# A change to a kernel

A Trainium2 kernel in raw Bass. Each change is traced through the code before it is run; then its result is given, and at the end why.

## The inputs

From the reference program:

~~~python
D_MODEL = 1024
BATCH = 1
SEQ = 256
DEPTH = 1
CHUNK = 64
HGRN_HEADS = 4
HGRN_DK = 128
HGRN_DV = 128
HGRN_WIDTH = HGRN_HEADS * HGRN_DK
HGRN_VWIDTH = HGRN_HEADS * HGRN_DV
HGRN_BLOCK = 16
HGRN_F_MIN = 1e-30
MLA_HEADS = 4
MLA_Q_RANK = 256
MLA_KV_RANK = 128
MLA_NOPE = 128
MLA_ROPE = 64
MLA_V = 128
MLA_QK = MLA_NOPE + MLA_ROPE
ROPE_THETA = 10000.0
Q_BLOCK = 128
MASK_VALUE = -1e30
S5_GROUPS = 32
S5_GROUP_CH = 16
S5_STATE = 64
S5_WIDTH = S5_GROUPS * S5_GROUP_CH
S5_DT_MIN = 0.001
S5_DT_MAX = 0.1
LRU_WIDTH = 512
LRU_BLOCKS = 8
LRU_BLOCK_W = LRU_WIDTH // LRU_BLOCKS
LRU_CONV = 4
LRU_C = 8.0
N_BRANCH = 4
BRANCH_WIDTH = 512
N_EXPERTS = 32
TOP_K = 4
EXPERT_FF = 1024
SWIGLU_ALPHA = 1.702
SWIGLU_LIMIT = 7.0
EXPERT_BLOCK = 256
DEEPNORM_ALPHA = (2.0 * DEPTH) ** 0.25
DEEPNORM_BETA = (8.0 * DEPTH) ** -0.25
LN_EPS = 1e-5
RMS_EPS = 1e-6
D_IN = sum(IN_SPLITS)
IN_OFFSETS = tuple(int(v) for v in np.cumsum(IN_SPLITS)[:-1])
~~~

The reference program's inputs, by name, type and shape:

~~~text
x: float32 [1, 256, 1024]
positions: int32 [1, 256]
w_in: float32 [1, 1024, 8128]
b_gate: float32 [1, 4, 1024]
hgrn_lb_logits: float32 [1, 512]
hgrn_norm_w: float32 [1, 512]
mla_q_norm_w: float32 [1, 256]
mla_wq_b: float32 [1, 256, 768]
mla_kv_norm_w: float32 [1, 128]
mla_wkv_b: float32 [1, 128, 1024]
s5_a_re: float32 [1, 32, 64]
s5_a_im: float32 [1, 32, 64]
s5_log_dt: float32 [1, 32]
s5_b_re: float32 [1, 32, 64, 16]
s5_b_im: float32 [1, 32, 64, 16]
s5_c_re: float32 [1, 32, 16, 64]
s5_c_im: float32 [1, 32, 16, 64]
s5_d: float32 [1, 32, 16]
s5_w_glu: float32 [1, 512, 512]
s5_b_glu: float32 [1, 512]
lru_conv_w: float32 [1, 4, 512]
lru_conv_b: float32 [1, 512]
lru_wa: float32 [1, 8, 64, 64]
lru_ba: float32 [1, 512]
lru_wx: float32 [1, 8, 64, 64]
lru_bx: float32 [1, 512]
lru_a_param: float32 [1, 512]
w_branch: float32 [1, 4, 512, 1024]
w_out: float32 [1, 1024, 1024]
ln1_w: float32 [1, 1024]
ln1_b: float32 [1, 1024]
ln2_w: float32 [1, 1024]
ln2_b: float32 [1, 1024]
router_w: float32 [1, 1024, 32]
router_b: float32 [1, 32]
moe_w1: float32 [1, 32, 1024, 2048]
moe_b1: float32 [1, 32, 2048]
moe_w2: float32 [1, 32, 1024, 1024]
moe_b2: float32 [1, 32, 1024]
~~~

## The kernel

This version passes the check below. Parts that the changes do not touch are left out, as marked.

~~~python
from contextlib import ExitStack
import numpy as np
import concourse.bass as bass
from concourse import mybir
ALU = mybir.AluOpType
ACT = mybir.ActivationFunctionType
F32 = mybir.dt.float32
I32 = mybir.dt.int32
U32 = mybir.dt.uint32
X = mybir.AxisListType.X
P = 128
SEQ = 256
D = 1024
KD = D // P
# ... lines 15 to 28 left out
NE = 32
TOPK = 4
FF = 1024
CAP = 64
NITEM = SEQ * TOPK // CAP
ALPHA = 2.0 ** 0.25
LN_EPS, RMS_EPS = 1e-5, 1e-6
F_MIN = 1e-30
LIMIT, SWA = 7.0, 1.702
# ... lines 38 to 71 left out
NPAIR = NE // 2
def encoder_layer(nc, A, out, dbg=None):
    with ExitStack() as ctx:
# ... lines 75 to 78 left out
        banks = ctx.enter_context(nc.psum_tensor("banks", [P, 8, 512], F32))
        bank = [banks[:, i, :] for i in range(8)]
        ring = sb("ring", [P, R2S * SLOT])
        merge_gate = ring[:, R1 * SLOT:].rearrange("p (c t) -> p c t", t=SEQ)
        ident = sb("ident", [P, P])
        ones = sb("ones", [P, P])
        ones_128 = sb("ones_128", [P, P])
        ones_256 = sb("ones_256", [P, P])
        earlier = sb("earlier", [P, P])
# ... lines 88 to 92 left out
        iota = sb("iota", [P, SEQ])
        vec = sb("vec", [P, NVEC])
        small = sb("small", [P, 512])
# ... lines 96 to 100 left out
        def at(off, *shape):
            n = int(np.prod(shape))
            assert off + n <= ARENA, (off, shape, ARENA)
            v = arena[:, off:off + n]
# ... lines 105 to 171 left out
        probsT = [sq.rearrange("p a b -> p (a b)")[:, i * SEQ:(i + 1) * SEQ].rearrange("p (a b) -> p a b", a=2) for i in range(2)]
        rows = sb("rows", [P, P])
        inv_freq = sb("inv_freq", [P, 1])
        pos_i = iota_i
        x_tok = acc[:, :, :].rearrange("p (h k) t -> p h (k t)", h=2)
        m = At(0)
        h_tok = m(2, D)
        y_acc = m(2, D)
        ln_w, ln_b = m(D), m(D)
        b1_all = m(2 * FF)
        xg = m(KD, CAP)
        g1, g2, g3 = m(512), m(512), m(512)
        actT = m(4, P)
        y_pair = m(D)
        wselT = m(2, P)
        hT = xT
        sel = m(2, CAP)
# ... lines 189 to 195 stand in the diff
        wTd = m(2, P)
        rb = m(NE)
        rw = m(KD, NE)
        cmp = m(NITEM, 96)
        item_off = m(NITEM)
        item_ef = m(NITEM)
        cand = m(3, 96)
        top_i = sb("top_i", [P, 2, 8], U32)
        item_e = sb("item_e", [1, 32], I32)
        x_res = y_acc
        landed = [sem(f"landed{i}") for i in range(R2S)]
        names = """chunk_used const_ready iota_ready iota_read x_in vec_in dt_in s5_in lru_in pos_in xT_psum xT_vec xT_act vec_psum vec_ready
            dt_rows dt_exp s5_small s5_mag s5_theta s5_trig0 exp_ready prep_psum prep_evac f_ready trig_ready bu_psum bu_free x_ready x_used
            y_evac gelu_ready glu_psum glu_gate yC_ready proj_evac xc_ready gate_psum gate_act absa_ready expa_ready sp_ready
            lru_exp lru_b2 lru_sqrt yD_ready cos_req cos_ready sq_ready ss_psum norm_ready mla_psum mla_evac mla_masked
            s_psum smax_ready sexp_ready p_norm pT_psum pT_ready o_psum o_evac lbe_req lbe_ready g_ready p_ready p_used hgT_psum kT_ready bd_ready
            vx_ready u_psum u_used st_ready ho_psum ho_evac hss_psum yA_ready merge_psum merge_used merge_done xres_in ln_in h_ready
            hT_psum hT_act rw_in logit_psum rs_req rs_ready rb_in b_in b_clear topexp_req topexp_ready route_ready rank_psum wT_psum wT_ready b2_psum b2_used
            sel_ready xg_psum xg_ready expert_chunk_used gmin_ready sig_ready act_ready at_psum at_ready ypair_vec ypair_act
            wselT_psum wselT_ready comb_psum comb_used ln2_in out_ready out_sent v_chain f_chain a_chain g_chain items_ready
            """.split()
        S = {n: sem(n) for n in names}
# ... lines 218 to 256 left out
        def _(sp):
# ... lines 258 to 268 left out
            with sp.Fori(1, NE) as e:
# ... lines 270 to 274 left out
            with sp.If(n_items > 0):
                with sp.Fori(0, n_items) as j:
                    e = sp.value_load(item_e[0:1, bass.ds(j, 1)], min_val=0, max_val=NE - 1)
                    for c in range(R2S):
                        sp.wait_ge(S["expert_chunk_used"], (j + NE - 1) * R2S + c + 1)
                        sp.dma_start(expert_slot(c), expert_source(e, c)).then_inc(landed[c], 16)
            sp.wait_ge(S["out_ready"], 1)
            sp.dma_start(out[0].rearrange("(h p) n -> p h n", p=P), y_acc).then_inc(S["out_sent"], 16)
            sp.wait_ge(S["out_sent"], 16)
        @block.gpsimd
        def _(pool):
            g = [0]
            def link(ins):
                g[0] += 1
                ins.then_inc(S["g_chain"], 1)
                pool.wait_ge(S["g_chain"], g[0])
            link(nc.gpsimd.memset(ident[:, :], 0.0))
            link(nc.gpsimd.affine_select(out=ident[:, :], in_=ident[:, :], compare_op=ALU.not_equal, fill=1.0,
                                         base=0, pattern=[[-1, P]], channel_multiplier=1))
            nc.gpsimd.memset(ones[:, :], 1.0).then_inc(S["const_ready"], 1)
# ... lines 295 to 298 left out
            nc.gpsimd.iota(iota_i[:, :], pattern=[[1, SEQ]], base=0, channel_multiplier=0).then_inc(S["iota_ready"], 1)
# ... lines 300 to 311 left out
            link(nc.gpsimd.memset(earlier[:, :], 1.0))
            nc.gpsimd.affine_select(out=earlier[:, :], in_=earlier[:, :], compare_op=ALU.is_gt, fill=0.0,
                                    base=0, pattern=[[1, P]], channel_multiplier=-1).then_inc(S["const_ready"], 1)
            pool.wait_ge(S["proj_evac"], PROJ.index(("hi", 1)) + 1)
            for n in range(8):
# ... lines 317 to 319 left out
                nc.gpsimd.tensor_tensor(v_exp[n % 2], hg_v[:, half, h * P:h * P + P].unsqueeze(1).to_broadcast([P, 8, P]),
                                        blockmask[:, :].unsqueeze(2).to_broadcast([P, 8, P]), ALU.mult).then_inc(S["vx_ready"], 1)
        NCONST = 8
        @block.scalar
        def _(act):
            ac = [0]
            def link(ins):
                ac[0] += 1
                ins.then_inc(S["a_chain"], 1)
                act.wait_ge(S["a_chain"], ac[0])
# ... lines 330 to 366 left out
            for r in (1, 3):
                act.wait_ge(S["xT_psum"], r + 1)
                nc.scalar.activation(xT[:, 2 * r:2 * r + 2, :].rearrange("p a b -> p (a b)"), bank[3 + r][:, :], ACT.Copy).then_inc(S["xT_act"], 1)
            act.wait_ge(S["vec_ready"], 1)
            for i in range(2):
                b = projected(("lx", i))
                nc.scalar.activation(lx[:, 2 * i:2 * i + 2, 3:3 + SEQ], b[:, :].rearrange("p (a b) -> p a b", a=2), ACT.Copy)\
# ... lines 374 to 384 left out
            for i in range(2):
                b = projected(("su", i))
                nc.scalar.activation(su[:, 2 * i:2 * i + 2, :].rearrange("p a b -> p (a b)"), b[:, :], ACT.Copy).then_inc(S["proj_evac"], 1)
# ... lines 388 to 395 left out
            nc.scalar.activation(cq_s.rearrange("p a b -> p (a b)"), b[:, :], ACT.Copy).then_inc(S["proj_evac"], 1)
            for i in range(4):
                act.wait_ge(S["prep_psum"], i + 1)
                dst = (bT[:, 0], bT[:, 1], cT[:, 0], cT[:, 1])[i]
                nc.scalar.activation(dst.rearrange("p a b -> p (a b)"), bank[3 + i][:, :], ACT.Copy, scale=-1.0 if i == 3 else 1.0)\
# ... lines 401 to 442 left out
            nc.scalar.activation(ckv, b[:, 0:SEQ], ACT.Copy).then_inc(S["proj_evac"], 1)
            root(rst.rearrange("p a b -> p (a b)"), 1)
            for n in range(6):
# ... lines 446 to 452 left out
                nc.scalar.activation(dst, bank[(6, 7, 5, 6, 7, 5)[n]][:, :], ACT.Copy).then_inc(S["mla_evac"], 1)
# ... lines 454 to 460 left out
            for n in range(8 + 2):
# ... lines 462 to 468 left out
                if n >= 1 and n - 1 < 8:
# ... lines 470 to 472 left out
                    nc.scalar.activation(probsT[i % 2][:, 0:nk, :].rearrange("p a b -> p (a b)"), bank[5 + i % 2][:, 0:nk * P], ACT.Copy).then_inc(S["pT_ready"], 1)
                if n >= 2 and n % 2 == 1:
                    h = (n - 3) // 2
                    if h >= 0:
                        act.wait_ge(S["o_psum"], h + 1)
                        nc.scalar.activation(yT[:, 1, h, :], bank[7][:, 0:SEQ], ACT.Copy).then_inc(S["o_evac"], 1)
            act.wait_ge(S["o_evac"], 4)
            for i in range(2):
                b = projected(("hi", i))
                for half in range(2):
                    ins = nc.scalar.activation(hg_v[:, half, 256 * i:256 * i + 256], b[:, half * 256:half * 256 + 256], ACT.Copy)
# ... lines 484 to 487 left out
            for i in range(2):
                act.wait_ge(S["hgT_psum"], i + 1)
                nc.scalar.activation(hg_kT[:, 4 * i:4 * i + 4, :].rearrange("p a b -> p (a b)"), bank[4 + i][:, :], ACT.Copy).then_inc(S["kT_ready"], 1)
            for h in range(HEADS):
# ... lines 492 to 495 left out
                nc.scalar.activation(hg_o, bank[7][:, 0:SEQ], ACT.Copy).then_inc(S["ho_evac"], 1)
# ... lines 497 to 499 left out
            act.dma_start(x_res, A["x"][0].rearrange("(h p) n -> p h n", p=P)).then_inc(S["xres_in"], 16)
            act.dma_start(ln_w, A["ln1_w"].to_broadcast([P, D])).then_inc(S["ln_in"], 16)
            act.dma_start(ln_b, A["ln1_b"].to_broadcast([P, D])).then_inc(S["ln_in"], 16)
            act.dma_start(rb, A["router_b"].to_broadcast([P, NE])).then_inc(S["rb_in"], 16)
            act.dma_start(rw, A["router_w"].rearrange("(k p) n -> p k n", p=P)).then_inc(S["rw_in"], 16)
            act.wait_ge(S["b_clear"], 1)
            act.dma_start(b1_all[0:NE, :], A["moe_b1"]).then_inc(S["b_in"], 16)
            act.dma_start(b2_all[0:NE, :], A["moe_b2"]).then_inc(S["b_in"], 16)
            for half in range(2):
                root(small[:, 314:315], 6 + half)
            for r in range(4):
                act.wait_ge(S["hT_psum"], r + 1)
                nc.scalar.activation(hT[:, 2 * r:2 * r + 2, :].rearrange("p a b -> p (a b)"), bank[r][:, :], ACT.Copy).then_inc(S["hT_act"], 1)
            act.dma_start(ln_w, A["ln2_w"].to_broadcast([P, D])).then_inc(S["ln2_in"], 16)
            act.dma_start(ln_b, A["ln2_b"].to_broadcast([P, D])).then_inc(S["ln2_in"], 16)
            act.wait_ge(S["topexp_req"], 1)
            for half in range(2):
# ... lines 517 to 545 stand in the diff
        def _(pe):
            mm = nc.tensor.matmul
            st = [0]
            pj = [0]
            def chunk(c):
                i = st[0]
                assert STREAM[i] == c, (STREAM[i], c)
                st[0] += 1
                pe.wait_ge(landed[i % R1], need[c])
                shape, _ = chunk_source(c)
                return slot(i % R1, *shape)
            def proj(c):
                w = chunk(c)
                i = pj[0]
                pj[0] += 1
                if i >= 2:
                    pe.wait_ge(S["proj_evac"], i - 1)
                b = bank[i % 2]
                if c[0] == "hi":
                    for half in range(2):
                        for k in range(KD):
                            last = mm(b[:, half * CW:half * CW + CW], xT[:, k, half * P:half * P + P], w[:, k, :], start=k == 0, stop=k == KD - 1)
                elif c[0] == "ckv":
                    for k in range(KD):
                        last = mm(b[:, 0:SEQ], w[:, k, 0:P], xT[:, k, :], start=k == 0, stop=k == KD - 1)
                    pe.wait_ge(S["glu_gate"], 4)
                    for half in range(2):
                        for k in range(KD):
                            for h in range(HEADS):
                                last = mm(bank[3 + half][32 * h:32 * h + 32, SEQ:], w[:, k, P + R2 * half:P + R2 * half + R2], xT[:, k, :],
                                          start=k == 0, stop=k == KD - 1)
                else:
                    for j in range(2):
                        for k in range(KD):
                            last = mm(b[:, j * SEQ:(j + 1) * SEQ], w[:, k, j * P:j * P + P], xT[:, k, :], start=k == 0, stop=k == KD - 1)
                last.then_inc(S["chunk_used"], 1)
            def merge(br, n):
                for dh in range(2):
                    w = chunk(("wb", br, dh))
                    for j in range(2):
                        u = 4 * n + 2 * dh + j
                        if u:
                            pe.wait_ge(S["merge_used"], u)
                        for i in range(2):
                            for k in range(4):
                                last = mm(bank[2][:, i * SEQ:(i + 1) * SEQ], w[:, k, (2 * j + i) * P:(2 * j + i + 1) * P], yT[:, br, k, :],
# ... lines 592 to 595 left out
            for r in range(4):
                for kk in range(2):
                    for half in range(2):
                        k = 2 * r + kk
                        last = nc.tensor.transpose(bank[3 + r][:, kk * SEQ + half * P:kk * SEQ + half * P + P], x_tok[:, half, k * P:k * P + P], ident[:, :])
                last.then_inc(S["xT_psum"], 1)
            pe.wait_ge(S["vec_in"], 16 * 14)
            nc.tensor.transpose(bank[7][:, 0:P], rows[:, :], ident[:, :])
            pe.wait_ge(S["dt_rows"], 1)
            nc.tensor.transpose(bank[7][:, P:P + S5T], small[0:S5T, 64:192], ident[0:S5T, 0:S5T]).then_inc(S["vec_psum"], 1)
# ... lines 606 to 612 left out
            for i in range(4):
                pe.wait_ge(S["xc_ready"], i + 1)
                mm(bank[3 + i][:, 0:SEQ], wa[:, i, :], xc[:, i, :], start=True, stop=True)
                mm(bank[3 + i][:, SEQ:], wx[:, i, :], xc[:, i, :], start=True, stop=True).then_inc(S["gate_psum"], 1)
# ... lines 617 to 621 left out
            for i in range(4):
                for q in range(4):
                    src = b_exp[:, i, 4 * q:4 * q + 4, :].rearrange("p a b -> p (a b)") if i < 2 else c_exp[:, i - 2, q, :]
                    last = nc.tensor.transpose(bank[3 + i][:, q * P:q * P + P], src, ident[:, :])
# ... lines 626 to 628 left out
            def drive(h):
                if h >= 2:
                    pe.wait_ge(S["bu_free"], h - 1)
                for i in range(2):
                    for j in (2 * h, 2 * h + 1):
                        q, r = j // 4, 32 * (j % 4)
                        last = mm(bank[3 + 2 * (h % 2) + j % 2][:, i * SEQ:(i + 1) * SEQ], bT[r:r + 32, i, q, :], su[r:r + 32, q, :],
                                  start=True, stop=True, tile_position=(r, 0))
                last.then_inc(S["bu_psum"], 1)
            def read_out(h):
# ... lines 639 to 642 left out
                for i, xs in ((0, xr), (1, xi)):
                    for j in (2 * h, 2 * h + 1):
                        r = 32 * (j % 4)
                        last = mm(bank[7][r:r + 32, 0:SEQ], cT[:, i, q, r:r + 32], xs[h % 2][:, j % 2, :], start=i == 0, stop=i == 1)
# ... lines 647 to 656 left out
            for j in range(4):
                for k in range(4):
                    last = mm(bank[3 + j // 2][:, (j % 2) * SEQ:(j % 2 + 1) * SEQ], w[:, k, j * P:j * P + P], s_out[:, k, :], start=k == 0, stop=k == 3)
# ... lines 660 to 664 left out
            mm(bank[5][:, 0:SEQ], ones_256[:, :], sq[:, 0, :], start=True, stop=False)
            mm(bank[5][:, 0:SEQ], ones_256[:, :], sq[:, 1, :], start=False, stop=True)
            mm(bank[5][:, SEQ:], ones_128[:, :], sq[:, 2, :], start=True, stop=True).then_inc(S["ss_psum"], 1)
            wq = chunk(("wq", 0))
            pe.wait_ge(S["norm_ready"], 1)
            for h in range(HEADS):
                for k in range(2):
                    last = mm(bank[6 + h // 2][:, (h % 2) * SEQ:(h % 2 + 1) * SEQ], wq[:, k, h * QK:h * QK + NOPE], cq[:, k, :], start=k == 0, stop=k == 1)
                if h % 2:
                    last.then_inc(S["mla_psum"], 1)
            for half in range(2):
                for h in range(HEADS):
                    for k in range(2):
                        lo = h * QK + NOPE + R2 * half
                        last = mm(bank[3 + half][32 * h:32 * h + 32, 0:SEQ], wq[:, k, lo:lo + R2], cq[:, k, :], start=k == 0, stop=k == 1)
            last.then_inc(S["chunk_used"], 1)
            wkv = chunk(("wkv", 0))
            for h in range(HEADS):
                if h == 2:
                    pe.wait_ge(S["mla_evac"], 1)
                last = mm(bank[5 + h // 2][:, (h % 2) * SEQ:(h % 2 + 1) * SEQ], wkv[:, 0, h * 256:h * 256 + NOPE], ckv, start=True, stop=True)
# ... lines 686 to 688 left out
            for half in range(2):
                pe.wait_ge(S["mla_evac"], 2 + half)
                mm(bank[7 - 2 * half][:, :].rearrange("p (a b) -> p a b", a=HEADS), ckv[:, half * P:half * P + P], wv, start=True, stop=True)\
# ... lines 692 to 696 left out
            for n in range(8 + 2):
                if n < 8:
# ... lines 699 to 703 left out
                    mm(b[:, 0:nk], qn[:, h, qt * P:qt * P + P], kn[:, h, 0:nk], start=True, stop=False)
                    mm(b[:, 0:nk], qm1[:, h, qt * P:qt * P + P], rp1[:, 1, 0:nk], start=False, stop=False)
                    mm(b[:, 0:nk], qm2[:, h, qt * P:qt * P + P], rp2[:, 1, 0:nk], start=False, stop=True).then_inc(S["s_psum"], 1)
                if 1 <= n <= 8:
# ... lines 708 to 711 left out
                    for kt in range(i % 2 + 1):
                        last = nc.tensor.transpose(bank[5 + i % 2][:, kt * P:kt * P + P], probs[i % 2][:, kt * P:kt * P + P], ident[:, :])
                    last.then_inc(S["pT_psum"], 1)
                if n >= 2:
# ... lines 716 to 720 left out
                    for kt in range(qt + 1):
                        last = mm(bank[7][:, qt * P:qt * P + P], vv[:, kt, h * VD:h * VD + VD], probsT[i % 2][:, kt, :], start=kt == 0, stop=kt == qt)
# ... lines 723 to 730 left out
            for t in range(BLK):
                pe.wait_ge(S["p_ready"], t + 1)
                for n in range(8):
                    last = mm(bank[3][:, n * BLK + t:n * BLK + t + 1], prod[t % 2][:, 8 * n:8 * n + 8, :].rearrange("p a b -> p (a b)"), ones[:, 0:1], start=True, stop=True)
                last.then_inc(S["p_used"], 1)
            pe.wait_ge(S["g_ready"], 1)
            for n in range(8):
                last = nc.tensor.transpose(bank[4 + n // 4][:, (n % 4) * P:(n % 4 + 1) * P], grow[:, 8 * n:8 * n + 8, :].rearrange("p a b -> p (a b)"), ident[:, :])
# ... lines 739 to 744 left out
            def outputs(h):
# ... lines 746 to 748 left out
                for half in range(2):
                    lo = half * P
                    mm(bank[7][:, lo:lo + P], hg_v[:, half, h * P:h * P + P], hg_bd[:, 2 * h + half, :], start=True, stop=False)
                    for b in range(8 * half, 8 * half + 8):
                        if b:
                            last = mm(bank[7][:, b * BLK:b * BLK + BLK], state[:, b - 1, :], q_inter[:, h * SEQ + b * BLK:h * SEQ + b * BLK + BLK],
                                      start=False, stop=b % 8 == 7)
                last.then_inc(S["ho_psum"], 1)
            for h in range(HEADS):
                for half in range(2):
                    n = 2 * h + half
                    pe.wait_ge(S["vx_ready"], n + 1)
                    for i in range(2):
# ... lines 762 to 764 left out
                        mm(bank[4 + u % 3][:, :], hg_kT[:, n, :], v_exp[n % 2][:, 4 * i:4 * i + 4, :].rearrange("p a b -> p (a b)"), start=True, stop=True)\
# ... lines 766 to 768 left out
                mm(bank[3][:, 0:SEQ], ones_128[:, :], hg_sq, start=True, stop=True).then_inc(S["hss_psum"], 1)
# ... lines 770 to 772 left out
            for i in range(4):
                w = chunk(("wo", i))
                for kk in range(2):
                    k = 2 * i + kk
                    for half in range(2):
                        for dh in range(2):
                            last = mm(bank[4 + 2 * half + dh][:, :], acc[:, k, half * P:half * P + P], w[:, kk, 512 * dh:512 * dh + 512],
                                      start=k == 0, stop=k == KD - 1)
                last.then_inc(S["chunk_used"], 1)
            pe.wait_ge(S["h_ready"], 2)
            for r in range(4):
                for kk in range(2):
                    for half in range(2):
                        k = 2 * r + kk
                        last = nc.tensor.transpose(bank[r][:, kk * SEQ + half * P:kk * SEQ + half * P + P], h_tok[:, half, k * P:k * P + P], ident[:, :])
                last.then_inc(S["hT_psum"], 1)
            pe.wait_ge(S["hT_act"], 4)
            pe.wait_ge(S["rw_in"], 16)
            for half in range(2):
                for k in range(KD):
# ... lines 793 to 831 stand in the diff
                last.then_inc(S["at_psum"], 1)
                pe.wait_ge(S["at_ready"], n + 1)
                for c in range(8, 12):
                    pe.wait_ge(landed[c], (n + 1) * 16 + 16 * uses[c])
                    w = expert_slot(c)
                    for kk in range(2):
                        r = 2 * (c - 8) + kk
                        fh, j = r // 4, r % 4
# ... lines 840 to 849 stand in the diff
                for i in range(4):
                    half, dh = i // 2, i % 2
                    if i >= 2:
# ... lines 853 to 867 stand in the diff
            V = nc.vector
            vc = [0]
            base = [0]
            tail = [False]
            fc = [0]
            def link(ins):
                if tail[0]:
                    fc[0] += 1
                    ins.then_inc(S["f_chain"], 1)
                    dve.wait_ge(S["f_chain"], fc[0])
                    return
                vc[0] += 1
                ins.then_inc(S["v_chain"], 1)
                dve.wait_ge(S["v_chain"], base[0] + vc[0])
            def inverse_root(dst, src, eps, nth):
                link(V.tensor_scalar(dst, src, eps, None, ALU.add))
# ... lines 884 to 888 left out
            V.tensor_copy(iota[:, :], iota_i[:, :]).then_inc(S["iota_read"], 1)
            dve.wait_ge(S["iota_read"], 1)
            dve.wait_ge(S["dt_in"], 16)
            V.tensor_copy(small[0:S5T, 64:192].rearrange("p (a b) -> p a b", a=2), small[0:S5T, 0:2].unsqueeze(2).to_broadcast([S5T, 2, 64])).then_inc(S["dt_rows"], 1)
# ... lines 893 to 971 left out
            def wide(v):
                return v.unsqueeze(2).to_broadcast([P, 16, 16])
# ... lines 974 to 988 left out
            def phases(q):
                s, c = sinT[q % 2], cosT[q % 2]
                for j in range(4):
                    ins = V.tensor_scalar(c[:, j, :], iota[:, :], small[:, 176 + 4 * q + j:177 + 4 * q + j], MAGIC, ALU.mult, ALU.add)
# ... lines 993 to 996 left out
                for j in range(4):
                    ins = V.scalar_tensor_tensor(s[:, j, :], iota[:, :], small[:, 176 + 4 * q + j:177 + 4 * q + j], c[:, j, :], ALU.mult, ALU.subtract)
# ... lines 999 to 1002 left out
            flat = "p a b -> p (a b)"
            dve.wait_ge(S["gate_act"], 8)
            link(V.tensor_tensor(lr_i.rearrange(flat), lr_i.rearrange(flat), xc.rearrange(flat), ALU.mult))
            dve.wait_ge(S["lru_exp"], 8)
            link(V.scalar_tensor_tensor(lr_t, lx[:, :, 0:SEQ], 1.0, lr_t, ALU.add, ALU.mult))
            V.tensor_scalar(lr_t.rearrange(flat), lr_t.rearrange(flat), 0.0, None, ALU.max).then_inc(S["lru_b2"], 1)
            dve.wait_ge(S["lru_sqrt"], 1)
            dve.wait_ge(S["lru_exp"], 12)
            link(V.tensor_tensor(lr_i.rearrange(flat), lr_i.rearrange(flat), lr_t.rearrange(flat), ALU.mult))
# ... lines 1012 to 1014 left out
            V.tensor_tensor(yT[:, 3].rearrange(flat), xc.rearrange(flat), lr_g.rearrange(flat), ALU.mult).then_inc(S["yD_ready"], 1)
# ... lines 1016 to 1063 left out
            V.tensor_tensor(yT[:, 2].rearrange(flat), yT[:, 2].rearrange(flat), s_out.rearrange(flat), ALU.mult).then_inc(S["yC_ready"], 1)
            dve.wait_ge(S["yC_ready"], 1)
            link(V.tensor_copy(cq.rearrange(flat), cq_s.rearrange(flat)))
            dve.wait_ge(S["proj_evac"], PROJ.index(("ckv", 0)) + 1)
            link(V.tensor_tensor(sq[:, 0:2, :].rearrange(flat), cq.rearrange(flat), cq.rearrange(flat), ALU.mult))
            V.tensor_tensor(sq[:, 2, :], ckv, ckv, ALU.mult).then_inc(S["sq_ready"], 1)
            dve.wait_ge(S["ss_psum"], 1)
            inverse_root(rst.rearrange(flat), bank[5][:, :], RMS_EPS, 1)
# ... lines 1072 to 1077 left out
            cb = cos_p.unsqueeze(1).to_broadcast([P, 2, SEQ])
            sb_ = sin_p.unsqueeze(1).to_broadcast([P, 2, SEQ])
# ... lines 1080 to 1085 left out
            for qm, rp in ((qm1, rp1), (qm2, rp2)):
                for h in range(HEADS):
                    ins = V.tensor_scalar(qm[:, h, :], rp[:, 0, :], headmask[:, h:h + 1], None, ALU.mult)
                    if not (rp is rp2 and h == HEADS - 1):
# ... lines 1090 to 1109 left out
            def merge(br):
                for j in range(4):
# ... lines 1112 to 1117 left out
                    gate = merge_gate[:, 8 * br + 2 * j:8 * br + 2 * j + 2, :].rearrange(flat)
                    dst = acc[:, 2 * j:2 * j + 2, :].rearrange(flat)
# ... lines 1120 to 1154 left out
            for n in range(8):
                ins = V.tensor_tensor(hg_bd[:, n, :].rearrange("p (a b) -> p a b", a=8),
                                      bank[3][:, n * BLK:n * BLK + BLK].unsqueeze(1).to_broadcast([P, 8, BLK]),
                                      blockmask[:, :].unsqueeze(2).to_broadcast([P, 8, BLK]), ALU.mult)
            ins.then_inc(S["bd_ready"], 1)
            merge(1)
            for h in range(HEADS):
# ... lines 1162 to 1165 left out
                    if b % 4 == 0:
                        dve.wait_ge(S["u_psum"], u + 1)
                    ub = bank[4 + u % 3][:, (b % 4) * P:(b % 4 + 1) * P]
                    if b == 0:
                        ins = V.tensor_copy(state[:, 0, :], ub)
                    else:
                        ins = V.scalar_tensor_tensor(state[:, b, :], state[:, b - 1, :], decay[:, NBLK * h + b, :], ub, ALU.mult, ALU.add)
                    if b % 4 == 3:
                        ins.then_inc(S["u_used"], 1)
                        dve.wait_ge(S["u_used"], u + 1)
                    else:
                        link(ins)
                V.tensor_copy(small[:, 504:505], state[:, 15, 0:1]).then_inc(S["st_ready"], 1)
                dve.wait_ge(S["hss_psum"], h + 1)
                dve.wait_ge(S["ho_evac"], 2 * h + 2)
                inverse_root(hg_rs, bank[3][:, 0:SEQ], RMS_EPS, 2 + h)
                link(V.scalar_tensor_tensor(hg_rs, hg_rs, v_("hnorm", h), hg_o, ALU.mult, ALU.mult))
# ... lines 1183 to 1188 stand in the diff
                for dh in range(2):
                    link(V.bn_stats(st_[:, dh, :], src[:, half, 512 * dh:512 * dh + 512]))
                link(V.bn_aggr(small[:, 312:314], st_))
                inverse_root(small[:, 314:315], small[:, 313:314], LN_EPS, nth)
                link(V.tensor_scalar(src[:, half, :], src[:, half, :], small[:, 312:313], small[:, 314:315], ALU.subtract, ALU.mult))
                link(V.tensor_tensor(src[:, half, :], src[:, half, :], ln_w, ALU.mult))
                return V.tensor_tensor(dst[:, half, :], src[:, half, :], ln_b, ALU.add)
            dve.wait_ge(S["xres_in"], 16)
            dve.wait_ge(S["ln_in"], 32)
            dve.wait_ge(S["chunk_used"], len(STREAM))
            for half in range(2):
                for dh in range(2):
                    link(V.scalar_tensor_tensor(x_res[:, half, 512 * dh:512 * dh + 512], x_res[:, half, 512 * dh:512 * dh + 512], ALPHA,
                                                bank[4 + 2 * half + dh][:, :], ALU.mult, ALU.add))
                norm(half, h_tok, x_res, 6 + half).then_inc(S["h_ready"], 1)
            dve.wait_ge(S["h_ready"], 2)
            dve.wait_ge(S["logit_psum"], 1)
            dve.wait_ge(S["rb_in"], 16)
            for half in range(2):
                link(V.tensor_tensor(logits[:, half, :], bank[4][:, half * NE:half * NE + NE], rb, ALU.add))
                link(V.max(top[:, half, :], logits[:, half, :]))
                link(V.max_index(top_i[:, half, :], top[:, half, :], logits[:, half, :]))
                ins = V.tensor_scalar(small[:, 232 + half:233 + half], top[:, half, 0:1], -1.0, None, ALU.mult)
                if half == 0:
                    link(ins)
# ... lines 1214 to 1219 stand in the diff
            for half in range(2):
                link(V.tensor_scalar(small[:, 216 + 8 * half:220 + 8 * half], small[:, 216 + 8 * half:220 + 8 * half], small[:, 238 + half:239 + half], None, ALU.mult))
                for j in range(TOPK):
# ... lines 1223 to 1237 stand in the diff
            link(V.tensor_tensor(cand[:, 1, :], cand[:, 1, :], cand[:, 0, :], ALU.mult))
            for dst, expert_code in ((item_ef, True), (item_off, False)):
                for b in range(3):
                    link(V.tensor_scalar(code[:, :, b:b + 1], iota[:, 0:NE].unsqueeze(2), 1.0 if expert_code else 0.0,
                                         0.0 if expert_code else float(CAP * (b + 1)), ALU.mult, ALU.add))
                link(V.tensor_scalar(small[:, 340:356], iota[:, 0:NITEM], 1.0, None, ALU.add))
                link(V.tensor_tensor(cmp, cand[:, 1, :].unsqueeze(1).to_broadcast([P, NITEM, 96]),
                                     small[:, 340:356].unsqueeze(2).to_broadcast([P, NITEM, 96]), ALU.is_equal))
                link(V.tensor_tensor(cmp, cmp, cand[:, 2, :].unsqueeze(1).to_broadcast([P, NITEM, 96]), ALU.mult))
# ... lines 1247 to 1275 stand in the diff
                dve.wait_ge(S["expert_chunk_used"], n * R2S + R2S)
                V.tensor_copy(y_pair[64 * u:64 * u + 64, 512:1024], bank[4][64:128, :]).then_inc(S["ypair_vec"], 1)
            def combine(m_):
                for i in range(4):
                    half, dh = i // 2, i % 2
                    dst = y_acc[:, half, 512 * dh:512 * dh + 512]
                    dve.wait_ge(S["comb_psum"], m_ * 4 + i + 1)
# ... lines 1283 to 1290 stand in the diff
            n_items = dve.value_load(item_e[0:1, NITEM:NITEM + 1], min_val=0, max_val=NITEM)
            before = vc[0]
            with dve.If(n_items > 0):
# ... lines 1294 to 1300 stand in the diff
            tail[0] = True
            for half in range(2):
                st_ = small[:, 300:312].rearrange("p (a b) -> p a b", a=2)
                src = y_acc
                for dh in range(2):
                    link(V.bn_stats(st_[:, dh, :], src[:, half, 512 * dh:512 * dh + 512]))
                link(V.bn_aggr(small[:, 312:314], st_))
                inverse_root(small[:, 314:315], small[:, 313:314], LN_EPS, 8 + half)
                link(V.tensor_scalar(src[:, half, :], src[:, half, :], small[:, 312:313], small[:, 314:315], ALU.subtract, ALU.mult))
                link(V.tensor_tensor(src[:, half, :], src[:, half, :], ln_w, ALU.mult))
                ins = V.tensor_tensor(src[:, half, :], src[:, half, :], ln_b, ALU.add)
                if half == 0:
                    link(ins)
            ins.then_inc(S["out_ready"], 1)
SHAPES = {
    "x": None, "positions": None, "w_in": (1024, 8128), "b_gate": (32, 128), "hgrn_lb_logits": (4, 128), "hgrn_norm_w": (4, 128),
    "mla_q_norm_w": (2, 128), "mla_wq_b": (256, 768), "mla_kv_norm_w": (1, 128), "mla_wkv_b": (128, 1024),
# ... lines 1318 to 1324 left out
def kernel(**inputs):
# ... lines 1326 to 1331 left out
    for name, shape in SHAPES.items():
        a = _np.ascontiguousarray(inputs[name])
        if shape is not None:
# ... lines 1335 to 1344 left out
~~~

## The check

Each version is built for the chip and then run in the instruction-level simulator with its race detector on. The run must end, and the outputs must be finite and agree with the reference within bounds. A version can fail by a data race, a semaphore race, a deadlock, NaN or inf, wrong values, a read of memory that it has not written, or a refusal by the build. The simulator fills memory that was never written with NaN and refuses most reads of bytes that still belong to an earlier tile.

## Change 1, to the kernel above

~~~diff
--- before.py
+++ after.py
@@ -189,7 +189,8 @@
         wsel = m(2, P)
         esel = m(CAP)
         logits = m(2, NE)
-        wfull, member, rank = m(2, NE), m(2, NE), m(2, NE)
+        wfull, rank = m(2, NE + 1), m(2, NE + 1)
+        member = m(2, NE)
         oneh = m(NE)
         top = m(2, 8)
         b2_all = m(D)
@@ -517,29 +518,34 @@
                 nc.scalar.activation(small[:, 216 + 8 * half:220 + 8 * half], top[:, half, 0:TOPK], ACT.Exp, bias=small[:, 232 + half:233 + half],
                                      accum_out=small[:, 236 + half:237 + half]).then_inc(S["topexp_ready"], 1)
             act.wait_ge(S["wT_psum"], 1)
-            nc.scalar.activation(wTd[0:NE].rearrange("p a b -> p (a b)"), bank[5][0:NE, 0:2 * P], ACT.Copy).then_inc(S["wT_ready"], 1)
-            def expert(n, u):
-                act.wait_ge(S["xg_psum"], n + 1)
+            nc.scalar.activation(wTd[0:NE].rearrange("p a b -> p (a b)"), bank[6][0:NE, 0:2 * P], ACT.Copy).then_inc(S["wT_ready"], 1)
+            def gathered(g):
+                act.wait_ge(S["xg_psum"], g + 1)
                 nc.scalar.activation(xg.rearrange("p a b -> p (a b)"), bank[5][:, :], ACT.Copy).then_inc(S["xg_ready"], 1)
+            def expert(n, u, gather_next=None):
                 act.wait_ge(S["gmin_ready"], n + 1)
                 nc.scalar.activation(g3, g1, ACT.Sigmoid, scale=SWA).then_inc(S["sig_ready"], 1)
                 act.wait_ge(S["at_psum"], n + 1)
                 nc.scalar.activation(actT.rearrange("p a b -> p (a b)"), bank[6][:, :], ACT.Copy).then_inc(S["at_ready"], 1)
+                if gather_next is not None:
+                    gathered(gather_next)
                 act.wait_ge(S["expert_chunk_used"], n * R2S + R2S)
                 nc.scalar.activation(y_pair[64 * u:64 * u + 64, 0:512], bank[4][0:64, :], ACT.Copy).then_inc(S["ypair_act"], 1)
-            def combine(m_):
+            def weights(m_):
                 act.wait_ge(S["wselT_psum"], m_ + 1)
                 nc.scalar.activation(wselT.rearrange("p a b -> p (a b)"), bank[7][:, 0:256], ACT.Copy).then_inc(S["wselT_ready"], 1)
+            gathered(0)
             with act.Fori(0, NPAIR) as p:
-                expert(p * 2, 0)
-                expert(p * 2 + 1, 1)
-                combine(p)
+                expert(p * 2, 0, p * 2 + 1)
+                weights(p)
+                expert(p * 2 + 1, 1, p * 2 + 2)
             act.wait_ge(S["items_ready"], 1)
             n_items = act.value_load(item_e[0:1, NITEM:NITEM + 1], min_val=0, max_val=NITEM)
             with act.If(n_items > 0):
                 with act.Fori(0, n_items) as j:
+                    gathered(j + NE + 1)
+                    weights(j + NPAIR)
                     expert(j + NE, 0)
-                    combine(j + NPAIR)
             for half in range(2):
                 root(small[:, 314:315], 8 + half)
         @block.tensor
@@ -793,39 +799,35 @@
                     last = mm(bank[4][:, half * NE:half * NE + NE], hT[:, k, half * P:half * P + P], rw[:, k, :], start=k == 0, stop=k == KD - 1)
             last.then_inc(S["logit_psum"], 1)
             pe.wait_ge(S["route_ready"], 1)
-            mm(bank[6][:, 0:NE], earlier[:, :], member[:, 0, :], start=True, stop=True)
-            mm(bank[6][:, NE:2 * NE], earlier[:, :], member[:, 1, :], start=True, stop=False)
-            mm(bank[6][:, NE:2 * NE], ones[:, :], member[:, 0, :], start=False, stop=True)
-            mm(bank[6][:, 2 * NE:3 * NE], ones[:, :], member[:, 0, :], start=True, stop=False)
-            mm(bank[6][:, 2 * NE:3 * NE], ones[:, :], member[:, 1, :], start=False, stop=True).then_inc(S["rank_psum"], 1)
+            mm(bank[4][:, 0:NE], earlier[:, :], member[:, 0, :], start=True, stop=True)
+            mm(bank[4][:, NE:2 * NE], earlier[:, :], member[:, 1, :], start=True, stop=False)
+            mm(bank[4][:, NE:2 * NE], ones[:, :], member[:, 0, :], start=False, stop=True)
+            mm(bank[4][:, 2 * NE:3 * NE], ones[:, :], member[:, 0, :], start=True, stop=False)
+            mm(bank[4][:, 2 * NE:3 * NE], ones[:, :], member[:, 1, :], start=False, stop=True).then_inc(S["rank_psum"], 1)
             for half in range(2):
-                last = nc.tensor.transpose(bank[5][0:NE, half * P:half * P + P], wfull[:, half, :], ident[:, :])
+                last = nc.tensor.transpose(bank[6][0:NE, half * P:half * P + P], wfull[:, half, 0:NE], ident[:, :])
             last.then_inc(S["wT_psum"], 1)
-            pe.wait_ge(S["wT_ready"], 1)
-            pe.wait_ge(S["b_in"], 32)
-            for half in range(2):
-                for dh in range(2):
-                    last = mm(bank[2 * half + dh][:, :], wTd[0:NE, half, :], b2_all[0:NE, 512 * dh:512 * dh + 512], start=True, stop=True)
-            last.then_inc(S["b2_psum"], 1)
-            pe.wait_ge(S["b2_used"], 1)
-            def expert(n, u):
-                pe.wait_ge(S["sel_ready"], n + 1)
+            def gather(g, u):
+                pe.wait_ge(S["sel_ready"], g + 1)
+                for i in range(2):
+                    for ct in range(2):
+                        mm(bank[2 * u + i][64 * ct:64 * ct + 64, :], esel, b1_all[:, i * FF + ct * 512:i * FF + ct * 512 + 512], start=True, stop=False)
                 for k in range(KD):
                     for half in range(2):
                         last = mm(bank[5][:, k * CAP:k * CAP + CAP], h_tok[:, half, k * P:k * P + P], sel[:, half, :], start=half == 0, stop=half == 1)
                 last.then_inc(S["xg_psum"], 1)
-                hb = (bank[0], bank[1])
-                for i in range(2):
-                    for ct in range(2):
-                        mm(hb[i][64 * ct:64 * ct + 64, :], esel, b1_all[:, i * FF + ct * 512:i * FF + ct * 512 + 512], start=True, stop=False)
-                pe.wait_ge(S["xg_ready"], n + 1)
+            def expert(n, u, g, gather_next=None):
+                pe.wait_ge(S["xg_ready"], g + 1)
                 for c in range(8):
                     pe.wait_ge(landed[c], (n + 1) * 16 + 16 * uses[c])
                     w = expert_slot(c)
                     for i in range(2):
                         for ct in range(2):
-                            last = mm(hb[i][64 * ct:64 * ct + 64, :], xg[:, c, :], w[:, i * FF + ct * 512:i * FF + ct * 512 + 512], start=False, stop=c == 7)
+                            last = mm(bank[2 * u + i][64 * ct:64 * ct + 64, :], xg[:, c, :], w[:, i * FF + ct * 512:i * FF + ct * 512 + 512], start=False, stop=c == 7)
                     last.then_inc(S["expert_chunk_used"], 1)
+                if gather_next is not None:
+                    pe.wait_ge(S["b2_used"], 1)
+                    gather(gather_next, 1 - u)
                 pe.wait_ge(S["act_ready"], n + 1)
                 for j in range(4):
                     last = nc.tensor.transpose(bank[6][:, j * P:j * P + P], g1[:, j * P:j * P + P], ident[:, :])
@@ -840,10 +842,11 @@
                         for dh in range(2):
                             last = mm(bank[4][64 * dh:64 * dh + 64, :], actT[:, j, 64 * fh:64 * fh + 64], w[:, kk, 512 * dh:512 * dh + 512], start=r == 0, stop=r == 7)
                     last.then_inc(S["expert_chunk_used"], 1)
-            def combine(m_, n, rows_):
+            def weights(rows_):
                 for half in range(2):
                     last = nc.tensor.transpose(bank[7][0:rows_, half * P:half * P + P], wsel[:, half, 0:rows_], ident[:, :])
                 last.then_inc(S["wselT_psum"], 1)
+            def combine(m_, n, rows_):
                 pe.wait_ge(S["wselT_ready"], m_ + 1)
                 pe.wait_ge(S["ypair_act"], n)
                 pe.wait_ge(S["ypair_vec"], n)
@@ -853,15 +856,25 @@
                         pe.wait_ge(S["comb_used"], m_ * 4 + i - 1)
                     mm(bank[6 + i % 2][:, :], wselT[0:rows_, half, :], y_pair[0:rows_, 512 * dh:512 * dh + 512], start=True, stop=True).then_inc(S["comb_psum"], 1)
                 pe.wait_ge(S["comb_used"], m_ * 4 + 4)
+            pe.wait_ge(S["b_in"], 32)
+            gather(0, 0)
+            pe.wait_ge(S["wT_ready"], 1)
+            for half in range(2):
+                for dh in range(2):
+                    last = mm(bank[(2, 3, 6, 7)[2 * half + dh]][:, :], wTd[:, half, :], b2_all[:, 512 * dh:512 * dh + 512], start=True, stop=True)
+            last.then_inc(S["b2_psum"], 1)
             with pe.Fori(0, NPAIR) as p:
-                expert(p * 2, 0)
-                expert(p * 2 + 1, 1)
+                expert(p * 2, 0, p * 2, p * 2 + 1)
+                weights(P)
+                expert(p * 2 + 1, 1, p * 2 + 1, p * 2 + 2)
                 combine(p, p * 2 + 2, P)
             pe.wait_ge(S["items_ready"], 1)
             n_items = pe.value_load(item_e[0:1, NITEM:NITEM + 1], min_val=0, max_val=NITEM)
             with pe.If(n_items > 0):
                 with pe.Fori(0, n_items) as j:
-                    expert(j + NE, 0)
+                    gather(j + NE + 1, 0)
+                    weights(CAP)
+                    expert(j + NE, 0, j + NE + 1)
                     combine(j + NPAIR, j + NE + 1, CAP)
         @block.vector
         def _(dve):
@@ -1183,6 +1196,8 @@
                 V.tensor_tensor(yT[:, 0, h, :], hg_rs, hg_g[:, h * SEQ:(h + 1) * SEQ], ALU.mult).then_inc(S["yA_ready"], 1)
             dve.wait_ge(S["yA_ready"], HEADS)
             merge(0)
+            V.memset(wTd, 0.0)
+            V.memset(b2_all, 0.0)
             V.memset(b1_all, 0.0).then_inc(S["b_clear"], 1)
             def norm(half, dst, src, nth):
                 st_ = small[:, 300:312].rearrange("p (a b) -> p a b", a=2)
@@ -1214,6 +1229,7 @@
             ins.then_inc(S["topexp_req"], 1)
             link(V.tensor_copy(sm(320, 16).rearrange("p (a b) -> p a b", a=2), top_i[:, :, :]))
             link(V.memset(wfull, 0.0))
+            link(V.memset(rank, -1.0))
             link(V.memset(member, 0.0))
             dve.wait_ge(S["topexp_ready"], 2)
             link(V.reciprocal(small[:, 238:240], small[:, 236:238]))
@@ -1223,15 +1239,33 @@
                     place = small[:, 320 + 8 * half + j:321 + 8 * half + j]
                     link(V.tensor_scalar(oneh, iota[:, 0:NE], place, None, ALU.is_equal))
                     link(V.tensor_tensor(member[:, half, :], member[:, half, :], oneh, ALU.add))
-                    link(V.scalar_tensor_tensor(wfull[:, half, :], oneh, small[:, 216 + 8 * half + j:217 + 8 * half + j], wfull[:, half, :], ALU.mult, ALU.add))
+                    link(V.scalar_tensor_tensor(wfull[:, half, 0:NE], oneh, small[:, 216 + 8 * half + j:217 + 8 * half + j], wfull[:, half, 0:NE], ALU.mult, ALU.add))
             V.tensor_copy(small[:, 506:507], wfull[:, 1, 31:32]).then_inc(S["route_ready"], 1)
             dve.wait_ge(S["rank_psum"], 1)
-            mf, rf = member.rearrange(flat), rank.rearrange(flat)
-            link(V.scalar_tensor_tensor(rf, bank[6][:, 0:2 * NE], 1.0, mf, ALU.add, ALU.mult))
-            link(V.tensor_scalar(rf, rf, -1.0, None, ALU.add))
+            rk_ = rank[:, :, 0:NE]
+            link(V.scalar_tensor_tensor(rk_, bank[4][:, 0:2 * NE].rearrange("p (a b) -> p a b", a=2), 1.0, member, ALU.add, ALU.mult))
+            link(V.tensor_scalar(rk_, rk_, -1.0, None, ALU.add))
+            def select(g, u, e, off=None):
+                for half in range(2):
+                    rk = rank[:, half, bass.ds(e, 1)]
+                    w = wfull[:, half, bass.ds(e, 1)]
+                    if off is None:
+                        V.tensor_scalar(sel[:, half, :], iota[:, 0:CAP], rk, None, ALU.is_equal)
+                        link(V.tensor_scalar(wsel[:, half, u * CAP:(u + 1) * CAP], iota[:, 0:CAP], rk, w, ALU.is_equal, ALU.mult))
+                    else:
+                        link(V.tensor_scalar(sel[:, half, :], iota[:, 0:CAP], off, rk, ALU.add, ALU.is_equal))
+                        link(V.tensor_scalar(wsel[:, half, 0:CAP], sel[:, half, :], w, None, ALU.mult))
+                V.tensor_scalar(esel, ones[:, 0:CAP], ident[:, bass.ds(e, 1)], None, ALU.mult).then_inc(S["sel_ready"], 1)
+            select(0, 0, 0)
+            dve.wait_ge(S["b2_psum"], 1)
+            for half in range(2):
+                for dh in range(2):
+                    link(V.scalar_tensor_tensor(y_acc[:, half, 512 * dh:512 * dh + 512], h_tok[:, half, 512 * dh:512 * dh + 512], ALPHA,
+                                                bank[(2, 3, 6, 7)[2 * half + dh]][:, :], ALU.mult, ALU.add))
+            V.tensor_copy(small[:, 508:509], y_acc[:, 1, 0:1]).then_inc(S["b2_used"], 1)
             code = cand[:, 2, :].rearrange("p (a b) -> p a b", b=3)
             for b in range(3):
-                link(V.tensor_scalar(cand[:, 0, :].rearrange("p (a b) -> p a b", b=3)[:, :, b:b + 1], bank[6][:, 2 * NE:3 * NE].unsqueeze(2),
+                link(V.tensor_scalar(cand[:, 0, :].rearrange("p (a b) -> p a b", b=3)[:, :, b:b + 1], bank[4][:, 2 * NE:3 * NE].unsqueeze(2),
                                      float(CAP * (b + 1)), None, ALU.is_gt))
             link(V.tensor_tensor_scan(cand[:, 1, :], ones[:, 0:96], cand[:, 0, :], 0.0, ALU.mult, ALU.add))
             link(V.tensor_copy(small[:, 507:508], cand[:, 1, 95:96]))
@@ -1247,29 +1281,12 @@
                 link(V.tensor_reduce(dst, cmp, X, ALU.add))
             link(V.tensor_copy(item_e[0:1, 0:NITEM], item_ef[0:1, :]))
             V.tensor_copy(item_e[0:1, NITEM:NITEM + 1], small[0:1, 507:508]).then_inc(S["items_ready"], 1)
-            dve.wait_ge(S["b2_psum"], 1)
-            for half in range(2):
-                for dh in range(2):
-                    link(V.scalar_tensor_tensor(y_acc[:, half, 512 * dh:512 * dh + 512], h_tok[:, half, 512 * dh:512 * dh + 512], ALPHA,
-                                                bank[2 * half + dh][:, :], ALU.mult, ALU.add))
-            V.tensor_copy(small[:, 508:509], y_acc[:, 1, 0:1]).then_inc(S["b2_used"], 1)
             dve.wait_ge(S["items_ready"], 1)
             before = vc[0]
-            CHAIN_E, CHAIN_C, CHAIN_I = 7, 4, 11
-            def expert(n, u, e, off=None):
-                for half in range(2):
-                    rk = rank[:, half, bass.ds(e, 1)]
-                    w = wfull[:, half, bass.ds(e, 1)]
-                    if off is None:
-                        V.tensor_scalar(sel[:, half, :], iota[:, 0:CAP], rk, None, ALU.is_equal)
-                        link(V.tensor_scalar(wsel[:, half, u * CAP:(u + 1) * CAP], iota[:, 0:CAP], rk, w, ALU.is_equal, ALU.mult))
-                    else:
-                        link(V.tensor_scalar(sel[:, half, :], iota[:, 0:CAP], off, rk, ALU.add, ALU.is_equal))
-                        link(V.tensor_scalar(wsel[:, half, 0:CAP], sel[:, half, :], w, None, ALU.mult))
-                V.tensor_scalar(esel, ones[:, 0:CAP], ident[:, bass.ds(e, 1)], None, ALU.mult).then_inc(S["sel_ready"], 1)
+            def swiglu(n, u):
                 dve.wait_ge(S["expert_chunk_used"], n * R2S + 8)
-                V.tensor_scalar(g1, bank[0][:, :], LIMIT, None, ALU.min).then_inc(S["gmin_ready"], 1)
-                link(V.tensor_scalar(g2, bank[1][:, :], LIMIT, -LIMIT, ALU.min, ALU.max))
+                V.tensor_scalar(g1, bank[2 * u][:, :], LIMIT, None, ALU.min).then_inc(S["gmin_ready"], 1)
+                link(V.tensor_scalar(g2, bank[2 * u + 1][:, :], LIMIT, -LIMIT, ALU.min, ALU.max))
                 dve.wait_ge(S["sig_ready"], n + 1)
                 link(V.scalar_tensor_tensor(g2, g2, 1.0, g1, ALU.add, ALU.mult))
                 V.tensor_tensor(g1, g2, g3, ALU.mult).then_inc(S["act_ready"], 1)
@@ -1283,8 +1300,13 @@
                     V.tensor_tensor(dst, dst, bank[6 + i % 2][:, :], ALU.add).then_inc(S["comb_used"], 1)
             with dve.Fori(0, NPAIR) as p:
                 base[0] = p * 8
-                expert(p * 2, 0, p * 2)
-                expert(p * 2 + 1, 1, p * 2 + 1)
+                dve.wait_ge(S["xg_psum"], p * 2 + 1)
+                select(p * 2 + 1, 1, p * 2 + 1)
+                swiglu(p * 2, 0)
+                dve.wait_ge(S["xg_psum"], p * 2 + 2)
+                dve.wait_ge(S["wselT_psum"], p + 1)
+                select(p * 2 + 2, 0, p * 2 + 2)
+                swiglu(p * 2 + 1, 1)
                 combine(p)
             per_pair = vc[0] - before
             assert per_pair == 8, per_pair
@@ -1294,7 +1316,8 @@
                 with dve.Fori(0, n_items) as j:
                     base[0] = j * 6 + (NPAIR - 1) * 8
                     e = dve.value_load(item_e[0:1, bass.ds(j, 1)], min_val=0, max_val=NE - 1)
-                    expert(j + NE, 0, e, item_off[:, bass.ds(j, 1)])
+                    select(j + NE + 1, 0, e, item_off[:, bass.ds(j, 1)])
+                    swiglu(j + NE, 0)
                     combine(j + NPAIR)
             assert vc[0] - before == 6, vc[0] - before
             dve.wait_ge(S["ln2_in"], 32)
~~~

### Trace

1. Hunks in order.
 - Layout: `wfull` and `rank` become `m(2, NE + 1)`, `member` stays `m(2, NE)`; the arena grows by 4 floats (16 bytes).
 - Scalar: `wTd` now comes from bank 6; `gathered(g)` (bank 5 to `xg`) and `weights(m_)` (bank 7 to `wselT`) are separate; the pair loop is re-ordered.
 - Tensor: ranks move to bank 4, the `wfull` transpose to bank 6; `gather(g, u)` writes banks 2u, 2u+1 and 5; b2 products go to banks 2, 3, 6, 7 with all 128 rows; `gather_next` runs inside `expert`.
 - Vector: memsets of `wTd`, `b2_all`, `rank`; `select` and `swiglu` replace `expert`; the b2 sum moves earlier; new waits on `xg_psum` and `wselT_psum`.

2. Layout. Is column 32 legal and written? The last trip, p = 15, calls `select(p * 2 + 2, 0, p * 2 + 2)` with e = 32. `rank` and `wfull` have 33 columns, `ident` 128. `link(V.memset(rank, -1.0))` and `link(V.memset(wfull, 0.0))` cover whole tiles, and the later writes touch only `0:NE`. So column 32 holds -1 and 0; `sel` is all zero because iota is never -1. `esel` picks row 32 of `b1_all`, which is zero from `V.memset(b1_all, 0.0)`, since the DMA fills only `[0:NE]`. The surplus gather is finite. The arena total cannot be compared with its limit because `ARENA` is left out; growth is 16 bytes.

3. New memsets. Could `V.memset(wTd, 0.0)` destroy live data of an earlier phase? It follows `merge(0)` on Vector, whose sums consume Tensor's last branch products; the HGRN scalar evacuations were waited for by `ho_evac`. The exact overlays of the arena are left out. In the printed order `wTd` lies between `b2_all` and `rb`, whose DMAs are issued by Scalar in this same stretch. No printed line shows a live reader.
 Are the first two memsets ordered before their next writers? Only the `b1_all` memset increments `b_clear`. The Trainium skill's PSUM page calls the Vector queue strict FIFO, and the last of the three carries the increment on completion; each earlier one has been followed by another datapath instruction. The skill's VectorE page warns of a stale tail for a dependent next read, but here the later accesses are on other queues behind `act.wait_ge(S["b_clear"], 1)`, after a full `b1_all` memset of 2048 columns. The `b2_all` DMA and the `wTd[0:NE]` evacuation both come after that wait.

4. b2 products with 128 rows. Rows 32 to 127 of both operands are zero from the memsets; rows 0 to 31 are waited for by `wT_ready` and `b_in` at 32, both DMAs' full count. Zero times zero adds nothing.

5. Banks before the loop. Bank 4: the logits were read by Vector before `route_ready`, and ranks are written after that wait. The three rank groups run one after another, each finished before the next `start=True`, at disjoint columns; their values stay. Bank 4 is next written by the down product of expert 0, behind `at_ready` 1, hence behind `act_ready` 1 from `swiglu(0, 0)`, which Vector issues after its count reads of `bank[4]`.
 Bank 6: the transpose output is read by Scalar before `wT_ready`; b2 goes into 6 after `pe.wait_ge(S["wT_ready"], 1)`. Banks 0 to 3 were emptied before `hT_act` 4. Banks 5 to 7 were emptied before `h_ready` 2.

6. Start-up order. Does anything wait in a ring? Vector: ranks, `select(0, 0, 0)` gives `sel_ready` 1, then waits for `b2_psum`. Tensor: `b_in`, `gather(0, 0)` needs `sel_ready` 1, gives `xg_psum` 1, then `wT_ready`, b2. Scalar: `wTd` evacuation on `wT_psum`, issued before the gather, then `gathered(0)`. Every wait has a producer already reachable.

7. Trip p = 0.
 - Vector waits `xg_psum` 1, `select(1, 1, 1)` gives `sel_ready` 2, then `swiglu(0, 0)` waits chunk count 8.
 - Tensor: `xg_ready` 1, eight chunks into banks 0, 1, then `b2_used` 1, `gather(1, 1)` on `sel_ready` 2 into banks 2, 3, giving `xg_psum` 2; then `act_ready` 1, transposes into bank 6, `at_ready` 1, down product, `weights(P)`.
 - Scalar: `gmin_ready` 1, sigmoid, `at_psum` 1, evacuation, `gathered(1)` on `xg_psum` 2, `ypair_act` 1, `weights(0)`.
 - Vector: chunk count 12, `ypair_vec` 1, `xg_psum` 2, `wselT_psum` 1, `select(2, 0, 2)`, `swiglu(1, 1)`.
 - Tensor: `xg_ready` 2, chunks into 2, 3, `gather(2, 0)` on `sel_ready` 3, and so on to `combine(0, 2, P)`.
 No ring appears.

8. Overwrites in the loop.
 - `xg`: could `gathered(1)` overwrite it while expert 0 reads? It waits on `xg_psum` 2, whose matmul follows all chunk matmuls; the skill's TensorE page says matmuls complete in program order.
 - Bank 5: `gather(g+1)` comes after `xg_ready` g+1 at the head of `expert`.
 - Banks 0, 1: `gather(2, 0)` needs `sel_ready` 3, and Vector increments it after both reads in `swiglu(0, 0)`. Banks 2, 3 for p = 1: `sel_ready` 4 follows `swiglu(1, 1)`; for p = 0 `b2_used` covers them.
 - `sel` and `esel`: the `xg_psum` waits of Vector come after bias and gather matmuls alike.
 - `wsel`: both halves are rewritten only after `wselT_psum` p+1.
 - Bank 7 and `wselT`: `weights` follows the prior `combine`, which ends on `comb_used` m*4+4; the first follows `b2_used`.
 - Bank 4 for n = 1: `at_ready` 2 follows `ypair_act` 1 on Scalar, and `act_ready` 2 follows `ypair_vec` 1 on Vector.

9. Accumulation. Bias matmuls start banks 2u and 2u+1 with `stop=False`; the two `ct` halves occupy different quadrants, so neither start clears the other. Between bias and chunks only banks 4, 5, 6, 7 receive matmuls, apart from the other pair of hidden banks. The bias survives. The surplus group from gather 32 is left open and is never read.

10. Middle trip p = 7 and last p = 15. At p = 7 the waits are `xg_psum` 15 and 16, `wselT_psum` 8, `sel_ready` 16 and 17: the counts agree. At p = 15 gather 32 gives `xg_psum` 33, `sel_ready` 33, and Scalar takes it as `gathered(32)`.

11. Item loop, j = 0. Vector `select(33)` gives `sel_ready` 34; Tensor's gather waits 34, gives `xg_psum` 34; `gathered(33)` waits 34; expert waits `xg_ready` 34; `weights` 16 waits 17. Was bank 5 emptied of gather 32? No wait on `xg_ready` 33 stands there, but `gathered(32)` precedes `ypair_act` 32 on Scalar, and Tensor's `combine(15, 32, P)` waits for that. Vector's rewrite of `sel` follows `comb_psum`, after gather 32. For j = 1 the previous `xg_ready` 34 was waited for, and the combine ended on `comb_used`.

12. Chain counts. `select` links 2, `swiglu` 2, so a pair makes 8, as asserted. With an offset, `select` links 4, giving 6, as asserted. `select(0, 0, 0)` and the b2 links come before `before = vc[0]`, with base 0. The removed `CHAIN_*` names appear in no printed line.

13. Operands. `bank[4][:, 0:2 * NE]` viewed as 2 by 32 matches `rk_` and `member`; one PSUM input only. The transposes and copies keep legal memories.

14. Weighing. No fault was followed to a failure. The riskiest new access is the early gather into banks 0 and 1 beside Vector's reads, closed by `sel_ready` being incremented after `swiglu` in Vector's order. The remaining doubt is the hidden overlay under `wTd` and the hidden arena limit. The forecast is a pass.

Verdict before the run: it passes the check (chance of passing: 86 in 100).

### Result

The version passed the check.

## Why change 1 passed

A near version failed with a data race:

~~~text
PsumBankConflict: PSUM bank conflict (core 0): PE WRITE(banks) and the earlier Activation READ(banks) both use PSUM bank 5, partitions 0-31, and nothing orders them: the earlier instruction is Activation instruction #196 and engine PE is only synchronized with Activation instructions through #195.
Prior Instruction I-768 : ACT Activation wait:S[wT_psum]>=1 out=[dt.float32@arena_set+13812:[[16912, 32], [1, 256]]] in=[dt.float32@banks_set+2560:[[4096, 32], [1, 256]], 0, 1, 0] func=ActivationFunctionType.Copy  update:S[wT_ready]++1
[cut]
~~~

From that version to this one:

~~~diff
--- before.py
+++ after.py
@@ -519,5 +519,5 @@
                                      accum_out=small[:, 236 + half:237 + half]).then_inc(S["topexp_ready"], 1)
             act.wait_ge(S["wT_psum"], 1)
-            nc.scalar.activation(wTd[0:NE].rearrange("p a b -> p (a b)"), bank[5][0:NE, 0:2 * P], ACT.Copy).then_inc(S["wT_ready"], 1)
+            nc.scalar.activation(wTd[0:NE].rearrange("p a b -> p (a b)"), bank[6][0:NE, 0:2 * P], ACT.Copy).then_inc(S["wT_ready"], 1)
             def gathered(g):
                 act.wait_ge(S["xg_psum"], g + 1)
@@ -806,5 +806,5 @@
             mm(bank[4][:, 2 * NE:3 * NE], ones[:, :], member[:, 1, :], start=False, stop=True).then_inc(S["rank_psum"], 1)
             for half in range(2):
-                last = nc.tensor.transpose(bank[5][0:NE, half * P:half * P + P], wfull[:, half, 0:NE], ident[:, :])
+                last = nc.tensor.transpose(bank[6][0:NE, half * P:half * P + P], wfull[:, half, 0:NE], ident[:, :])
             last.then_inc(S["wT_psum"], 1)
             def gather(g, u):
~~~

The easiest break is at start-up. `gather(0, 0)` now runs before `pe.wait_ge(S["wT_ready"], 1)` and writes bank 5 with `mm(bank[5][:, k * CAP:k * CAP + CAP], ...)`. Scalar's copy of the transposed weights, `activation(wTd[0:NE]..., bank[6][0:NE, 0:2 * P], ACT.Copy)`, may still be in flight then: the gather waits only for `b_in` and `sel_ready`, and neither follows that copy. The copy reads bank 6, so the two never share a bank. Bank 6's next writer is a b2 product, issued after the `wT_ready` wait.

The near version kept transpose and copy in bank 5. Its message names that pair: a PE write and Activation's read, I-768, waiting on `wT_psum` and updating `wT_ready`, on bank 5, partitions 0-31, with PE synchronized only through #195 while the read is #196. The two lines that differ move both to bank 6.

In the kernel before the change bank 5 was safe, because Tensor waited `wT_ready` and `b2_used` before any expert's gather.

The deciding rule, in the message and the Trainium skill's PSUM page, is that two engines' accesses to one bank and quadrant must be ordered. The page reports errors and wrong data on trn2 when they overlap; the near version on a chip is not run.

The trace in hindsight. The forecast was right. Step 5 decided it: bank 6 is drained before `wT_ready`, and b2 enters after that wait. It never states that the copy may overlap `gather(0, 0)` on bank 5, the pair the near version broke; step 6 even lists that gather before `wT_ready`.

The counts hold: 33 columns, `sel_ready` 17 after p = 7, `xg_psum` 33 after p = 15, links 2 + 2 per expert (8 a pair) and 4 + 2 per item.

Step 14 calls the gather into banks 0 and 1 riskiest; its closing line is sound, but bank 5 at start-up was nearer to failing.

Steps 2 and 3 rested on the left-out arena limit and overlays; the pass settles both for the simulator.

To carry over. When a matmul group is moved ahead of a semaphore wait, list the PSUM banks it writes and check that no other engine's read formerly ordered by that wait still uses one of them.
